# A change to a kernel

A Trainium2 kernel in raw Bass. Each change is traced through the code before it is run; then its result is given, and at the end why.

## The inputs

From the reference program:

~~~python
D_MODEL = 1024
BATCH = 1
SEQ = 4096
DEPTH = 1
DEC_BATCH = 1
DEC_SEQ = 32
PAST_LEN = 4096
CHUNK = 64
D_MIX = D_MODEL
D_A = D_MIX // 2
D_B = D_MIX - D_A
CONV_A = 3
CONV_B = 31
RMS_EPS = 1e-6
LN_EPS = 1e-5
D_IN = 4 * D_A + 3 * D_B
SPLITS = [D_A, 2 * D_A, 3 * D_A, 4 * D_A, 4 * D_A + D_B, 4 * D_A + 2 * D_B]
kernel_name = "hybrid_shortconv_conformerconv_stream_step"
_drawn_inputs = setup_inputs
def setup_inputs(seed: int = 0) -> dict:
    key = jax.random.key(seed)
    ks = jax.random.split(key, 14)
    f32 = jnp.float32
    return {
        "x_prompt": jax.random.normal(ks[0], (BATCH, SEQ, D_MODEL), f32),
        "x_sample": jax.random.normal(ks[1], (DEC_BATCH, DEC_SEQ, D_MODEL), f32),
        "state_conv_a": jax.random.normal(ks[2], (DEPTH, DEC_BATCH, CONV_A - 1, D_A), f32),
        "state_conv_b": 0.5 * jax.random.normal(ks[3], (DEPTH, DEC_BATCH, CONV_B - 1, D_B), f32),
        "norm_g": 1.0 + 0.02 * jax.random.normal(ks[4], (DEPTH, D_MODEL), f32),
        "w_in": jax.random.normal(ks[5], (DEPTH, D_MODEL, D_IN), f32) * D_MODEL ** -0.5,
        "conv_a_w": jax.random.normal(ks[6], (DEPTH, CONV_A, D_A), f32) * CONV_A ** -0.5,
        "conv_b_w": jax.random.normal(ks[7], (DEPTH, CONV_B, D_B), f32) * CONV_B ** -0.5,
        "conv_b_bias": 0.02 * jax.random.normal(ks[8], (DEPTH, D_B), f32),
        "ln_b_g": 1.0 + 0.02 * jax.random.normal(ks[9], (DEPTH, D_B), f32),
        "ln_b_b": 0.02 * jax.random.normal(ks[10], (DEPTH, D_B), f32),
        "w_out": jax.random.normal(ks[11], (DEPTH, D_MIX, D_MODEL), f32) * D_MIX ** -0.5,
        "final_norm_g": 1.0 + 0.02 * jax.random.normal(ks[12], (D_MODEL,), f32),
    }
def setup_inputs(seed=0):
    import zlib
    import numpy as np
    out = dict(_drawn_inputs(seed))
    spreads = {}
    factors = {'conv_b_bias': 6.37, 'ln_b_g': 8.0, 'ln_b_b': 8.0, 'final_norm_g': 2.888}
    for name, (base, spread) in spreads.items():
        noise = np.random.default_rng([zlib.crc32(name.encode()), seed]).standard_normal(out[name].shape)
        drawn = base * np.exp(spread * noise) if base else spread * noise
        out[name] = __import__('jax').numpy.asarray(drawn.astype(out[name].dtype))
    for name, factor in factors.items():
        out[name] = (out[name] * factor).astype(out[name].dtype)
    return out
~~~

## The kernel

This version passes the check below. Parts that the changes do not touch are left out, as marked.

~~~python
import concourse.bass as bass
from concourse import mybir
from contextlib import ExitStack
F32 = mybir.dt.float32
F32R = mybir.dt.float32r
I32 = mybir.dt.int32
ALU = mybir.AluOpType
ACT = mybir.ActivationFunctionType
P = 128
D = 1024
KC = D // P
DA = 512
JT = DA // P
# ... lines 14 to 16 left out
RMS_EPS, LN_EPS = 1e-6, 1e-5
RMS_SCALE = D ** -0.5
PASSES = 2
BLOCKS = 9
TB = 460
# ... lines 22 to 28 stand in the diff
UH0 = UW - (HA + SAMPLE + HA + TB - P0)
ACCW = VW - HB
AC0 = ACCW - TB
TILES = [("g", 0), ("a", 0), ("g", 1), ("a", 1), ("zb", 0), ("zb", 1), ("h", 0), ("c", 0),
         ("b", 0), ("z", 0), ("h", 1), ("c", 1), ("b", 1), ("z", 1)]
SECTION = {"h": 0, "b": 1, "c": 2, "z": 3, "a": 4, "g": 5, "zb": 6}
# ... lines 35 to 41 stand in the diff
def splits_at(p, i, m):
    if not isinstance(i, int):
# ... lines 44 to 56 left out
    if _k < len(_b):
        TAPS.append(_b[_k])
# ... lines 59 to 67 stand in the diff
LN_OPS = 17
SAMPLE_ROWS = SEQ // P
RSQRT_SEED = 1597463007.0
def build_program(nc, A):
    ctx = ExitStack()
    with ctx:
        def sb(name, shape, dt=F32, scope=ctx):
            return scope.enter_context(nc.sbuf_tensor(name, shape, dt))
        def sb_two(name, shape, scope=ctx):
            with ExitStack() as short:
                split = sb(name, shape, F32R, short)
            return split, sb(f"{name}_f32", shape, F32, scope)
        def sem(name):
            return ctx.enter_context(nc.semaphore(name))
# ... lines 82 to 90 stand in the diff
        bias_b = sb("conv_b_bias_sb", [P, JT])
        wa = sb("conv_a_taps", [P, JT, KA])
        hist_b = sb("hist_b", [P, JT, HB])
        hist_a = sb("hist_a", [P, JT, HA])
        ln_g = sb("ln_g", [P, JT])
# ... lines 96 to 109 stand in the diff
        acc = sb("conv_b_acc", [P, 2, ACCW], F32, early)
        szb = sb("szb", [P, TB], F32, early)
        ca = sb("conv_a_acc", [P, TB], F32, early)
# ... lines 113 to 117 left out
        ta = sb("ln_tmp_a", [P, 2, OB])
        tb = sb("ln_tmp_b", [P, 2, OB])
        mix2, mix2_f32 = sb_two("mixed_1", [P, 2, 2 * JT, OB])
        def slot(m):
            t, n = (W, m) if m < 12 else (W2, m - 12)
            return t[:, n * SLOT:n * SLOT + D], t[:, n * SLOT + D:(n + 1) * SLOT]
        mix1, mix1_f32 = (t[:, 8 * SLOT:12 * SLOT].rearrange("p (l e t) -> p l e t", l=2, t=OB)
                          for t in (W, W_f32))
# ... lines 126 to 154 stand in the diff
        w_scaled = sem("w_scaled")
        w_hi = sem("w_hi")
        w_lo = sem("w_lo")
        projected = sem("projected")
        act_evac = sem("act_evacuated")
# ... lines 160 to 162 left out
        gated = sem("gated_steps")
# ... lines 164 to 174 left out
        ln_mean = sem("ln_mean")
        ln_sq = sem("ln_squares")
        ln_var = sem("ln_var")
# ... lines 178 to 184 left out
        h_sumsq = sem("h_sumsq")
        h_ms = sem("h_mean_square")
        h_rstd = sem("h_rstd")
        y_done = sem("y_done")
        y_out = [sem(f"y_out_{s}") for s in range(2)]
        def need(eng, s, value):
            if not (isinstance(value, int) and value <= 0):
                eng.wait_ge(s, value)
        def v_count(p, i, j):
            return 20 * p + 2 * (j + 1) if first(i) else 20 * p + 3 + 2 * i + j
        STEP = {"u": (2, 1), "taps": (5, 4), "b": (7, 5), "out": (9, 6)}
        def gated_count(p, i, j, what, back=0):
# ... lines 197 to 220 stand in the diff
        def ln_cols(L):
            return S0 if is_last(L) else P0 + L * OB
# ... lines 223 to 242 left out
        block = ctx.enter_context(nc.Block())
        @block.sync
        def _(sp):
            chan = lambda t: t.rearrange("(j p) k -> p j k", p=P)
            consts = [(wb[:, :, :], chan(A["conv_b_w"])), (wa[:, :, :], chan(A["conv_a_w"])),
# ... lines 248 to 271 stand in the diff
                if p < PASSES:
                    k, j = TILES[m]
                    src = A["w_in"][SECTION[k] * JT + 2 * p + j]
                else:
                    src = A["w_out"][P * m:P * (m + 1), :]
                sp.dma_start(raw[:, c % 2, :], src).then_inc(w_in_s[c % 2], 16)
            def spill(dram, p, j, nj=1):
                return dram[P * (2 * p + j):P * (2 * p + j + nj), :].rearrange("(j p) t -> p j t", p=P)
            def store_conv(p, i, n):
                sp.wait_ge(taps_done, NT * n + NT)
                dst = spill(conv_d, p, 0, 2)
# ... lines 283 to 299 left out
            def load_cb(L, s):
# ... lines 301 to 303 left out
                src = conv_d.rearrange("(j p) t -> p j t", p=P)[:, :, bass.ds(ln_cols(L), w)]
                sp.dma_start(cb[s][:, :, 0:w], src).then_inc(cb_in[s], 16)
            def load_mix(L, s):
# ... lines 307 to 309 left out
                for at, dram, arrived in ((0, outa_d, oa_in), (JT, zb_d, zt_in)):
                    if isinstance(L, int) and L == 0:
                        sp.wait_ge(projected, M * LAST + (9 if at == 0 else 10))
# ... lines 313 to 326 stand in the diff
                        sp.wait_ge(projected, M * LAST)
                        sp.wait_ge(conv_out, 16 * (LAST - 1))
                        sp.wait_ge(conv_out0, 16 * PASSES)
                        load_cb(0, 0)
                    if m == 3 and last(n):
                        load_cb(1, 1)
                        sp.dma_start(fgain[:, :], A["final_norm_g"].to_broadcast([P, D])).then_inc(fg_in, 16)
                    if m == AT["z", 0] and last(n):
                        sp.wait_ge(zb_out, 32 * (LAST + 1))
                        sp.wait_ge(outa_out, 32 * LAST)
                        load_mix(0, 0)
                    if m in (AT["zb", 0], AT["zb", 1]):
                        store_zb(p, i, n, m - AT["zb", 0])
                    if m in (AT["z", 0], AT["z", 1]):
                        store_outa(p, i, n, int(m == AT["z", 1]))
                if first(i):
                    store_states(p, i, "sample")
# ... lines 344 to 367 stand in the diff
                return A[f"{name}_prompt"][bass.ds(P * R, P), :]
            def load_residual(R, s, rows):
                need(sp, h_done, R - 1)
                src = rows_of(R, "x")
                sp.dma_start(raw[0:rows, s, :], src).then_inc(res_in[s], 16)
# ... lines 373 to 375 left out
            def step(L, s):
                if more(L, 2):
                    load_cb(L + 2, s)
                for r, (R, rs, rows) in enumerate(row_tiles(L)):
                    if not is_last(L):
                        sample = isinstance(R, int) and R + 1 == SAMPLE_ROWS
# ... lines 382 to 390 left out
            sp.wait_ge(conv_out, 16 * (LAST + 1))
            sp.wait_ge(state_out, 64 * PASSES)
            run_steps(sp, step)
            sp.wait_ge(y_out[0], 16 * (SEQ // P // 2 + 1))
# ... lines 395 to 414 stand in the diff
                w = raw[:, c % 2, :].rearrange("p (k c) -> p k c", k=KC)
                pool.tensor_tensor(w, w, gain[:, :].unsqueeze(2).to_broadcast([P, KC, P]),
                                   ALU.mult).then_inc(w_scaled, 1)
            def weight_low(m):
                c = M * PASSES + m
                pool.wait_ge(w_hi, c + 1)
                hi, lo = slot(m)
                pool.tensor_tensor(lo, raw[:, c % 2, :], hi.bitcast(F32), ALU.subtract).then_inc(w_lo, 1)
# ... lines 423 to 436 left out
            def proj_block(p, i, n, q):
                for m in range(-1, M):
                    w = splits_at(p, i, m + 1)
                    if w and w[0] < PASSES:
                        scale_w(*w)
# ... lines 442 to 471 stand in the diff
                        sums(L + 2, s)
# ... lines 473 to 499 stand in the diff
                    act.wait_ge(w_scaled, c + 1)
                else:
                    act.wait_ge(w_in_s[c % 2], 16 * (c // 2 + 1))
                if p:
                    act.wait_ge(projected, M * (BLOCKS * p - 1) + m + 1)
                act.activation(slot(m)[0], raw[:, c % 2, :], ACT.Copy).then_inc(w_hi, 1)
            def evacuate(p, i, n, q, m):
# ... lines 507 to 516 stand in the diff
                elif kind == "zb":
                    need(act, zb_out, 32 * n + 16 * j)
                    act.activation(szb[:, :], bank, ACT.Silu).then_inc(act_evac, 1)
                elif kind == "h":
                    if j == 0:
                        act.wait_ge(v_ready, v_count(p, i, 0))
                    else:
                        act.wait_ge(gated, gated_count(p, i, 0, "u"))
                    act.activation(tmp[:, 0, :], bank, ACT.Copy).then_inc(act_evac, 1)
                else:
                    if j == 0:
                        act.wait_ge(v_ready, v_count(p, i, 1))
# ... lines 529 to 537 stand in the diff
                if isinstance(L, int) and L == 0:
                    act.wait_ge(projected, M * LAST + 11)
                act.activation(MIX[s][:, 1, 0:JT, 0:w], MIX_F32[s][:, 0, 0:JT, 0:w],
                               ACT.Copy).then_inc(a_hi, 1)
# ... lines 542 to 547 left out
            def silus(L, s):
                w = ln_width(L)
                act.wait_ge(ln, ln_event(L, 15))
                for j in range(JT):
                    act.activation(cb[s][:, j, 0:w], cb[s][:, j, 0:w], ACT.Silu, scale=ln_g[:, j:j + 1],
                                   bias=ln_b[:, j:j + 1]).then_inc(ln_silu, 1)
# ... lines 554 to 561 left out
            def proj_block(p, i, n, q):
                for m in range(-1, M):
                    w = splits_at(p, i, m)
                    if w:
                        weight_high(*w)
                    if m in ACT_TILES:
                        evacuate(p, i, n, q, m)
# ... lines 569 to 584 stand in the diff
            def row_square(R, s, rows):
                act.wait_ge(h_done, R + 1)
                act.activation(out_pair(s)[0:rows, :], hrow[0:rows, s, :], ACT.Square, scale=RMS_SCALE,
                               accum_out=ssq[0:rows, s:s + 1]).then_inc(h_sumsq, 1)
            def step(L, s):
# ... lines 590 to 593 left out
                    if more(L, 1) and r < 3:
                        (mixed_a_high, silus, mixed_b_high)[r](L + 1, 1 - s)
# ... lines 596 to 606 stand in the diff
                hi, lo = slot(m)
                dve.tensor_tensor(lo, raw[:, c % 2, :], hi.bitcast(F32), ALU.subtract).then_inc(w_lo, 1)
# ... lines 609 to 622 left out
            def make_v(p, i, n, q, j):
                if j == 0:
# ... lines 625 to 631 stand in the diff
                                      ALU.mult).then_inc(v_ready, 1)
            def tap(p, i, n, x):
                j, k = TAPS[x]
                a, w = (0, ACCW) if first(i) else (AC0, TB)
                window, dst = v[:, j, a + k:a + k + w], acc[:, j, a:a + w]
                jj = 2 * p + j
                if k == 0:
# ... lines 639 to 643 left out
                    dve.tensor_scalar(dst, window, wb[:, jj, 0:1], bias_b[:, jj:jj + 1], ALU.mult,
                                      ALU.add).then_inc(taps_done, 1)
                else:
                    dve.wait_ge(taps_done, NT * n + TAP_AT[j, k - 1] + 1)
                    dve.scalar_tensor_tensor(dst, window, wb[:, jj, k:k + 1], dst, ALU.mult,
                                             ALU.add).then_inc(taps_done, 1)
# ... lines 650 to 656 stand in the diff
                    dve.tensor_tensor(u[:, j, at:at + w], ps[:, bank, c:c + w], tmp[:, 0, c:c + w],
                                      ALU.mult).then_inc(gated, 1)
                jj = 2 * p + j
                for k in range(KA):
                    dve.wait_ge(gated, gated_count(p, i, j, "taps", back=KA - k))
# ... lines 662 to 664 left out
                    else:
                        dve.scalar_tensor_tensor(ca[:, :], u[:, j, k:k + TB], wa[:, jj, k:k + 1],
                                                 ca[:, :], ALU.mult, ALU.add).then_inc(gated, 1)
            def halves(i):
                return [(UH0, S0, SAMPLE), (P0, P0, TB - P0)] if first(i) else [(0, 0, TB)]
# ... lines 670 to 676 stand in the diff
            def gate_z(p, i, n, q, j):
                dve.wait_ge(act_evac, 8 * n + (6 if j == 0 else 8))
                dve.wait_ge(gated, gated_count(p, i, j, "b"))
                for a, c, w in halves(i):
                    dve.tensor_tensor(tmp[:, 1, c:c + w], ca[:, a:a + w], tmp[:, 1, c:c + w],
                                      ALU.mult).then_inc(gated, 1)
# ... lines 683 to 689 stand in the diff
                instruction().then_inc(ln, 1)
# ... lines 691 to 697 stand in the diff
                dve.wait_ge(ln_sq, 2 * L + 2)
                chained(L, 2, lambda: dve.tensor_tensor(tb[:, :, 0:w], tb[:, :, 0:w], ta[:, :, 0:w], ALU.add))
# ... lines 700 to 706 stand in the diff
                                                        ALU.mult, ALU.add))
                for k in range(3):
# ... lines 709 to 726 left out
            def proj_block(p, i, n, q):
                done = 0
                stops = tap_stops_last if last(n) else TAP_STOPS
                window_edges(p, i, n)
                for m in range(M):
                    w = splits_at(p, i, m)
                    if w and w[0] < PASSES:
                        weight_low(*w)
                    if last(n):
                        for what in first_ln.get(m, []):
                            what(0, 0)
                    if m in serve:
                        serve[m][0](p, i, n, q, serve[m][1])
# ... lines 740 to 762 stand in the diff
            run_blocks(dve, proj_block)
            def add_residual(R, s, rows):
                dve.wait_ge(out_done, R + 1)
                dve.wait_ge(res_in[s], 8 * (R - s) + 16)
# ... lines 767 to 773 left out
            def step(L, s):
# ... lines 775 to 797 left out
                    finish_rows(*tiles[3])
            dve.wait_ge(fg_in, 16)
# ... lines 800 to 822 stand in the diff
                kind, j = TILES[b]
                if m < PROJ_BANKS:
# ... lines 825 to 831 stand in the diff
                    pe.wait_ge(v_ready, v_count(p, i, j))
                else:
# ... lines 834 to 863 stand in the diff
                pe.wait_ge(ln, ln_event(L, LN_OPS))
                need(pe, h_sumsq, R - 1)
                mx = MIX[s]
                for half_d in range(2):
                    cols = slice(512 * half_d, 512 * half_d + 512)
                    terms = []
                    for e in range(KC):
                        hi, lo = slot(e)
                        terms.append((mx[:, 1, e, P * r:P * (r + 1)], mx[:, 0, e, P * r:P * (r + 1)],
                                      hi[:, cols], lo[:, cols]))
                    mm = split_product(ps[:, 2 * rs + half_d, :], terms)
                mm.then_inc(out_done, 1)
            def step(L, s):
                n1 = not is_last(L)
                if n1:
                    mean(L + 1)
                for r, (R, rs, _) in enumerate(row_tiles(L)):
# ... lines 881 to 888 stand in the diff
    import numpy as _np
# ... lines 890 to 892 left out
    c = _np.ascontiguousarray
# ... lines 894 to 901 stand in the diff
        "norm_g": by_tile(g["norm_g"][0]),
        "w_in": c(g["w_in"][0].reshape(KC, P, n_tiles, P).transpose(2, 1, 0, 3)).reshape(n_tiles, P, D),
# ... lines 904 to 917 left out
    A, feed = {}, {}
    for name, a in arrays.items():
        feed[f"in_{name}"] = a
        A[name] = nc.dram_tensor(f"in_{name}", a.shape, _mybir.dt.from_np(a.dtype), kind="ExternalInput").ap()
    for name, shape in outs.items():
        A[name] = nc.dram_tensor(f"out_{name}", shape, F32, kind="ExternalOutput").ap()
# ... lines 924 to 928 left out
~~~

## The check

Each version is built for the chip and then run in the instruction-level simulator with its race detector on. The run must end, and the outputs must be finite and agree with the reference within bounds. A version can fail by a data race, a semaphore race, a deadlock, NaN or inf, wrong values, a read of memory that it has not written, or a refusal by the build. The simulator fills memory that was never written with NaN and refuses most reads of bytes that still belong to an earlier tile.

## Change 1, to the kernel above

~~~diff
--- before.py
+++ after.py
@@ -22,7 +22,8 @@
 PAD = BLOCKS * TB - SEQ - SAMPLE
 S0, P0 = PAD, PAD + SAMPLE
 TOK = BLOCKS * TB
-ROWS = [P, P, P, TB - 3 * P]
+STAT_COLS = 4
+STAT_ROWS = TB // STAT_COLS
 VW = HB + SAMPLE + HB + (TB - P0)
 VH = VW - TB - HB
 UW = HA + TB
@@ -35,7 +36,8 @@
 M = len(TILES)
 AT = {t: m for m, t in enumerate(TILES)}
 ACT_TILES = [m for m, (k, _) in enumerate(TILES) if k in ("g", "zb", "h", "z")]
-PROJ_BANKS = 4
+PROJ_BANKS = 7
+STAT_BANK = 7
 SLOT = 2 * D
 LEAD = 3
 EARLY = 8
@@ -59,9 +61,12 @@
 NT = len(TAPS)
 TAP_AT = {t: x for x, t in enumerate(TAPS)}
 TAP_STOPS = {1: 13, 3: 28, 5: 39, 8: 45, 9: 57, 12: NT}
-RSTD_AT = {-1: (0,), 1: (1,), 5: (2,), 6: (3,)}
-LOAD_X_AT = {-1: (0, 1), 3: (2,), 5: (3,)}
-TRANSPOSE_AT = {3: 0, 5: 1, 9: 2, 11: 3}
+SQUARE_AT = {0: 0, 1: 1}
+RSTD_AT = 4
+SCALE_AT = {6: 0, 7: 1}
+HIGH_AT = {8: 0, 10: 1}
+LOW_AT = {9: 0, 11: 1}
+HALF = KC // 2
 OB = 512
 RT = OB // P
 OBLOCKS = SEQ // OB
@@ -82,9 +87,9 @@
         conv_d = nc.dram_tensor("conv_spill", [DA, TOK], F32).ap()
         zb_d = nc.dram_tensor("zb_spill", [DA, TOK], F32).ap()
         outa_d = nc.dram_tensor("outa_spill", [DA, TOK], F32).ap()
+        rstd_d = nc.dram_tensor("rstd_spill", [1, BLOCKS * P * STAT_COLS], F32).ap()
         W, W_f32 = sb_two("w_split", [P, 12 * SLOT])
         raw = sb("w_raw", [P, 2, D])
-        ident = sb("ident", [P, P])
         mean_w = sb("mean_w", [P, P])
         gain = sb("gain", [P, KC])
         wb = sb("conv_b_taps", [P, JT, KB])
@@ -96,14 +101,19 @@
         ln_b = sb("ln_b", [P, JT])
         minus_half = sb("minus_half", [P, 1])
         eps = sb("rms_eps", [P, 1])
-        ssq = sb("row_mean_sq", [P, 4])
-        mean_sq = sb("row_mean_sq_eps", [P, 4])
-        rstd = sb("rstd", [P, 4])
+        ones = sb("ones", [P, 1])
+        x_var = sb("x_mean_square_eps", [P, STAT_COLS])
+        x_rs = sb("x_rstd_columns", [P, STAT_COLS])
+        ssq = sb("row_mean_sq", [P, 2])
+        mean_sq = sb("row_mean_sq_eps", [P, 2])
+        rstd = sb("rstd", [P, 2])
         early = ExitStack()
-        xT0 = sb("xT0", [P, 2, KC, TB], F32R, early)
-        xrow = sb("x_rows", [P, 2, D], F32, early)
-        W2, W2_f32 = sb_two("w_split_2", [P, 2 * SLOT], early)
-        xT = [xT0, sb("xT1", [P, 2, KC, TB], F32R, early)]
+        xT0, xT0_f32 = sb_two("xT0", [P, 2, KC, TB], early)
+        spread = sb("rstd_spread", [P, TB], F32, early)
+        sb("early_gap", [P, 4 * OB - TB], F32, early)
+        W2 = sb("w_split_2", [P, 2 * SLOT], F32R, early)
+        xT1, xT1_f32 = sb_two("xT1", [P, 2, KC, TB], early)
+        xT, xT_f32 = [xT0, xT1], [xT0_f32, xT1_f32]
         v = sb("v", [P, 2, VW], F32, early)
         u = sb("u", [P, 2, UW], F32, early)
         tmp = sb("gates", [P, 2, TB], F32, early)
@@ -126,29 +136,26 @@
         MIX = [mix1, mix2[:, :, :, :]]
         MIX_F32 = [mix1_f32, mix2_f32[:, :, :, :]]
         ps = ctx.enter_context(nc.psum_tensor("ps", [P, 8, 512], F32))
-        def starts(N):
-            return isinstance(N, int) and N == 0
-        def banks(N, r):
-            b = 2 * (r % 2) + (0 if starts(N) and r >= 2 else 4)
-            return ps[:, b:b + 2, :]
-        def turned(N, r):
-            return banks(N, r).rearrange("p b (c t) -> p (b c) t", t=P)
-        def rows_at(N, r):
-            if starts(N) and r >= 2:
-                return W2_f32[:, D * (r - 2):D * (r - 1)]
-            return xrow[:, r % 2, :]
+        def x_stats(N):
+            if isinstance(N, int) and N == 0:
+                return ps[0:STAT_ROWS, 0:STAT_COLS, 0]
+            return ps[0:STAT_ROWS, STAT_BANK, 0:STAT_COLS]
+        def half_of(q, h, part):
+            return xT_f32[q][:, part, HALF * h:HALF * (h + 1), :]
         def out_pair(s):
             return ps[:, 2 * s:2 * s + 2, :].rearrange("p b t -> p (b t)")
         const_in = sem("const_in")
         ready0 = sem("pool_consts_ready")
         gain_in = sem("norm_g_in")
-        x_in = [sem(f"x_rows_in_{s}") for s in range(2)]
-        x_in0 = [sem(f"x_rows_in_first_{r}") for r in (2, 3)]
-        x_sumsq = sem("x_sumsq")
-        x_ms = sem("x_mean_square")
+        x_in = [sem(f"xT_in_{h}") for h in range(2)]
+        x_sq = sem("x_squares")
+        x_sum = sem("x_squares_summed")
+        x_stat = sem("x_mean_square")
+        x_ms = sem("x_mean_square_eps")
         x_rstd = sem("x_rstd")
+        x_rstd_out = sem("x_rstd_out")
+        x_spread = sem("x_rstd_spread")
         x_scaled = sem("x_scaled")
-        x_turned = sem("x_turned")
         x_hi = sem("x_hi")
         x_lo = sem("x_lo")
         w_in_s = [sem(f"w_raw_in_{s}") for s in range(2)]
@@ -197,24 +204,27 @@
             if first(i):
                 return 114 * p + 9 * j + STEP[what][0] - back
             return 114 * p + 6 + 12 * i + 6 * j + STEP[what][1] - back
-        def gated_count_before(p, i, what):
+        def gated_count_before(p, i, j, what):
             if first(i):
-                return gated_count(p - 1, BLOCKS - 1, 1, what) if p else 0
-            return 114 * p + 12 * i + STEP[what][1]
+                return gated_count(p - 1, BLOCKS - 1, j, what) if p else 0
+            return 114 * p + 12 * i - 6 + 6 * j + STEP[what][1]
         def edge_count(p, i):
             return 21 * p + 5 if first(i) else 21 * p + 5 + 2 * i
         def first(i):
             return isinstance(i, int) and i == 0
-        def run_blocks(eng, block):
+        def run_blocks(eng, block, peeled=1):
             for p in range(PASSES):
-                block(p, 0, BLOCKS * p, p)
-                pairs = (BLOCKS - 1) // 2 - 1
+                pairs = (BLOCKS - peeled) // 2 - 1
+                for i in range(peeled):
+                    block(p, i, i + BLOCKS * p, (BLOCKS * p + i) % 2)
                 with eng.Fori(0, pairs) as it:
                     for o in range(2):
-                        i = 2 * it + (1 + o)
-                        block(p, i, i + BLOCKS * p, (BLOCKS * p + 1 + o) % 2)
-                for i in range(1 + 2 * pairs, BLOCKS):
+                        i = 2 * it + (peeled + o)
+                        block(p, i, i + BLOCKS * p, (BLOCKS * p + peeled + o) % 2)
+                for i in range(peeled + 2 * pairs, BLOCKS):
                     block(p, i, i + BLOCKS * p, (BLOCKS * p + i) % 2)
+        def following(p, i):
+            return (p + 1, 0) if isinstance(i, int) and i == BLOCKS - 1 else (p, i + 1)
         LAST = PASSES * BLOCKS - 1
         def last(n):
             return isinstance(n, int) and n == LAST
@@ -248,24 +258,20 @@
                       (hist_b[:, :, :], chan(A["state_conv_b"])), (hist_a[:, :, :], chan(A["state_conv_a"])),
                       (bias_b[:, :], A["conv_b_bias"]),
                       (ln_g[:, :], A["ln_b_g"]), (ln_b[:, :], A["ln_b_b"])]
-            def load_x(N, i, r):
-                s = r % 2
-                if starts(N) and r >= 2:
-                    src = A["x_prompt"][P * r - P0:P * r - P0 + ROWS[r], :]
-                    sp.dma_start(rows_at(N, r)[0:ROWS[r], :], src).then_inc(x_in0[r - 2], 16)
-                    return
-                need(sp, x_turned, 4 * N + r - 1)
-                if r == 0:
-                    cuts = [0, S0, P0, P]
-                    for a, b in zip(cuts, cuts[1:]):
-                        if first(i) and a < P0:
-                            src = A["x_sample"][0:b - a, :]
-                        else:
-                            src = A["x_prompt"][bass.ds(TB * i - P0 + a, b - a), :]
-                        sp.dma_start(xrow[a:b, s, :], src).then_inc(x_in[s], 16)
+            def load_x(i, q, h):
+                src = A["xT"][i, :, h]
+                sp.dma_start(half_of(q, h, 1), src.rearrange("p (k t) -> p k t", t=TB)).then_inc(x_in[h], 16)
+            def spread_rstd(p, i, N):
+                columns = bass.ds(P * STAT_COLS * i, TB)
+                if p == 0:
+                    sp.wait_ge(x_rstd, N + 1)
+                    dst = rstd_d[0, columns].rearrange("(r c) -> r c", c=STAT_COLS)
+                    sp.dma_start(dst, x_rs[0:STAT_ROWS, :]).then_inc(x_rstd_out, 16)
+                    sp.wait_ge(x_rstd_out, 16 * (N + 1))
                 else:
-                    src = A["x_prompt"][bass.ds(TB * i - P0 + P * r, ROWS[r]), :]
-                    sp.dma_start(xrow[0:ROWS[r], s, :], src).then_inc(x_in[s], 16)
+                    sp.wait_ge(x_scaled, 2 * N)
+                sp.dma_start(spread[:, :], rstd_d[:, columns].to_broadcast([P, TB])
+                             ).then_inc(x_spread, 16)
             def load_w(p, m):
                 c = M * p + m
                 need(sp, w_lo, c - 1)
@@ -313,14 +319,17 @@
                     src = dram.rearrange("(j p) t -> p j t", p=P)[:, :, bass.ds(ln_cols(L), w)]
                     sp.dma_start(MIX_F32[s][:, 0, at:at + JT, 0:w], src).then_inc(arrived[s], 16)
             def proj_block(p, i, n, q):
-                nxt = i + 1 if not isinstance(i, int) else (i + 1) % BLOCKS
+                nxt = following(p, i)
                 for m in range(-1, M):
                     w = splits_at(p, i, m + 1)
                     if w:
                         load_w(*w)
-                    if m in LOAD_X_AT and not last(n):
-                        for r in LOAD_X_AT[m]:
-                            load_x(n + 1, nxt, r)
+                    if m == -1 and not last(n):
+                        need(sp, projected, M * n)
+                        for h in range(2):
+                            load_x(nxt[1], 1 - q, h)
+                    if m == RSTD_AT and not last(n):
+                        spread_rstd(*nxt, n + 1)
                     if m == 1 and not first(i):
                         store_conv(p, i - 1, n - 1)
                     if m == -1 and last(n):
@@ -344,24 +353,16 @@
                 if isinstance(i, int) and i == BLOCKS - 1:
                     store_states(p, i, "prompt")
                     store_conv(p, i, n)
-            def blocks():
-                for p in range(PASSES):
-                    proj_block(p, 0, BLOCKS * p, None)
-                    proj_block(p, 1, BLOCKS * p + 1, None)
-                    with sp.Fori(2, BLOCKS - 1) as i:
-                        proj_block(p, i, i + BLOCKS * p, None)
-                    proj_block(p, BLOCKS - 1, BLOCKS * p + BLOCKS - 1, None)
             load_x(0, 0, 0)
             load_w(0, 0)
             load_x(0, 0, 1)
             sp.dma_start(gain[:, :], A["norm_g"]).then_inc(gain_in, 16)
-            load_x(0, 0, 2)
-            load_x(0, 0, 3)
             load_w(0, 1)
             for dst, src in consts:
                 sp.dma_start(dst, src).then_inc(const_in, 16)
+            spread_rstd(0, 0, 0)
             load_w(0, 2)
-            blocks()
+            run_blocks(sp, proj_block, peeled=3)
             def rows_of(R, name):
                 if isinstance(R, int) and R == SAMPLE_ROWS:
                     return A[f"{name}_sample"]
@@ -395,20 +396,37 @@
             sp.wait_ge(y_out[1], 16 * (SEQ // P // 2))
         @block.gpsimd
         def _(pool):
-            pool.memset(ident[:, :], 0.0).then_inc(ready0, 1)
+            pool.memset(ones[:, :], 1.0).then_inc(ready0, 1)
+            pool.memset(eps[:, :], RMS_EPS).then_inc(ready0, 1)
+            pool.memset(minus_half[:, :], -0.5).then_inc(ready0, 1)
             pool.memset(mean_w[:, :], 1.0 / DA).then_inc(ready0, 1)
-            pool.memset(minus_half[:, :], -0.5).then_inc(ready0, 1)
-            pool.memset(eps[:, :], RMS_EPS).then_inc(ready0, 1)
             pool.wait_ge(ready0, 4)
-            pool.affine_select(out=ident[:, :], in_=ident[:, :], compare_op=ALU.not_equal, fill=1.0,
-                               base=0, pattern=[[-1, P]], channel_multiplier=1).then_inc(ready0, 1)
-            def row_rstd(r, rows, sumsq, ms, done, count):
-                pool.wait_ge(sumsq, count)
+            def row_rstd(r, rows, count):
+                pool.wait_ge(h_sumsq, count)
                 pool.tensor_tensor(mean_sq[0:rows, r:r + 1], ssq[0:rows, r:r + 1], eps[0:rows, :],
-                                   ALU.add).then_inc(ms, 1)
-                pool.wait_ge(ms, count)
+                                   ALU.add).then_inc(h_ms, 1)
+                pool.wait_ge(h_ms, count)
                 pool.tensor_tensor(rstd[0:rows, r:r + 1], mean_sq[0:rows, r:r + 1],
-                                   minus_half[0:rows, :], ALU.pow).then_inc(done, 1)
+                                   minus_half[0:rows, :], ALU.pow).then_inc(h_rstd, 1)
+            def x_sums(N, q):
+                pool.wait_ge(x_sq, 2 * N + 2)
+                for step, k in enumerate((4, 2, 1)):
+                    if step:
+                        pool.wait_ge(x_sum, 3 * (N - 1) + step)
+                    sq = xT_f32[q][:, 0]
+                    pool.tensor_tensor(sq[:, 0:k], sq[:, 0:k], sq[:, k:2 * k], ALU.add).then_inc(x_sum, 1)
+            def x_row_rstd(N):
+                pool.wait_ge(x_ms, N + 1)
+                need(pool, x_rstd_out, 16 * N)
+                pool.tensor_tensor(x_rs[0:STAT_ROWS, :], x_var[0:STAT_ROWS, :],
+                                   minus_half[0:STAT_ROWS, :].to_broadcast([STAT_ROWS, STAT_COLS]),
+                                   ALU.pow).then_inc(x_rstd, 1)
+            def x_scale(N, q, h):
+                pool.wait_ge(x_in[h], 16 * (N + 1))
+                pool.wait_ge(x_spread, 16 * (N + 1))
+                raw_x = half_of(q, h, 1)
+                pool.tensor_tensor(raw_x, raw_x, spread[:, :].unsqueeze(1).to_broadcast([P, HALF, TB]),
+                                   ALU.mult).then_inc(x_scaled, 1)
             def scale_w(p, m):
                 c = M * p + m
                 pool.wait_ge(w_in_s[c % 2], 16 * (c // 2 + 1))
@@ -442,30 +460,29 @@
                     w = splits_at(p, i, m)
                     if w and w[0] == PASSES:
                         weight_low(w[1])
-                    if m in RSTD_AT and not last(n):
-                        for r in RSTD_AT[m]:
-                            row_rstd(r, ROWS[r], x_sumsq, x_ms, x_rstd, 4 * n + 5 + r)
+                    if not last(n):
+                        if m == 1 and following(p, i)[0] == 0:
+                            x_sums(n + 1, 1 - q)
+                        if m == RSTD_AT and following(p, i)[0] == 0:
+                            x_row_rstd(n + 1)
+                        if m in SCALE_AT:
+                            x_scale(n + 1, 1 - q, SCALE_AT[m])
                     if last(n) and m == 1:
                         sums(0, 0)
                     if last(n) and m == M - 4:
                         sums(1, 1)
                     if last(n) and m == M - 2:
                         a_low(0, 0)
-            row_rstd(0, P, x_sumsq, x_ms, x_rstd, 1)
-            row_rstd(1, P, x_sumsq, x_ms, x_rstd, 2)
-            row_rstd(2, P, x_sumsq, x_ms, x_rstd, 3)
             pool.wait_ge(gain_in, 16)
-            row_rstd(3, ROWS[3], x_sumsq, x_ms, x_rstd, 4)
-            for m in range(LEAD):
-                scale_w(0, m)
-            for p in range(PASSES):
-                proj_block(p, 0, BLOCKS * p, None)
-                with pool.Fori(1, BLOCKS - 1) as i:
-                    proj_block(p, i, i + BLOCKS * p, None)
-                proj_block(p, BLOCKS - 1, BLOCKS * p + BLOCKS - 1, None)
+            scale_w(0, 0)
+            x_row_rstd(0)
+            scale_w(0, 1)
+            x_scale(0, 0, 1)
+            scale_w(0, 2)
+            run_blocks(pool, proj_block)
             def step(L, s):
                 for r, (R, rs, rows) in enumerate(row_tiles(L)):
-                    row_rstd(rs, rows, h_sumsq, h_ms, h_rstd, R + 1)
+                    row_rstd(rs, rows, R + 1)
                     if r == 0 and more(L, 1):
                         a_low(L + 1, 1 - s)
                     if r == 2 and more(L, 2):
@@ -473,27 +490,17 @@
             run_steps(pool, step)
         @block.scalar
         def _(act):
-            def square(N, r):
-                s, rows = r % 2, ROWS[r]
-                if starts(N):
-                    act.wait_ge(x_in[r] if r < 2 else x_in0[r - 2], 48 if r == 0 else 16)
-                else:
-                    act.wait_ge(x_in[s], (64 if s == 0 else 32) * N + {0: 32, 1: 0, 2: 48, 3: 16}[r])
-                    act.wait_ge(x_lo, 4 * N + r - 1)
-                act.activation(banks(N, r)[0:rows, :, :].rearrange("p b t -> p (b t)"),
-                               rows_at(N, r)[0:rows, :], ACT.Square, scale=RMS_SCALE,
-                               accum_out=ssq[0:rows, r:r + 1]).then_inc(x_sumsq, 1)
-            def scale(N, r):
-                s, rows = r % 2, ROWS[r]
-                act.wait_ge(x_rstd, 4 * N + r + 1)
-                act.activation(xrow[0:rows, s, :], xrow[0:rows, s, :], ACT.Copy,
-                               scale=rstd[0:rows, r:r + 1]).then_inc(x_scaled, 1)
-            def high(N, r, q):
-                if r == 0:
-                    need(act, projected, M * (N - 1))
-                act.wait_ge(x_turned, 4 * N + r + 1)
-                act.activation(xT[q][:, 0, :, P * r:P * r + ROWS[r]], turned(N, r)[:, :, 0:ROWS[r]],
-                               ACT.Copy).then_inc(x_hi, 1)
+            def square(N, q, h):
+                act.wait_ge(x_in[h], 16 * (N + 1))
+                act.activation(half_of(q, h, 0), half_of(q, h, 1), ACT.Square,
+                               scale=RMS_SCALE).then_inc(x_sq, 1)
+            def x_mean_square(N):
+                act.wait_ge(x_stat, N + 1)
+                act.activation(x_var[0:STAT_ROWS, :], x_stats(N), ACT.Identity,
+                               bias=eps[0:STAT_ROWS, :]).then_inc(x_ms, 1)
+            def high(N, q, h):
+                act.wait_ge(x_scaled, 2 * N + h + 1)
+                act.activation(xT[q][:, 0, HALF * h:HALF * (h + 1), :], half_of(q, h, 1), ACT.Copy).then_inc(x_hi, 1)
             def weight_high(p, m):
                 c = M * p + m
                 if p < PASSES:
@@ -507,10 +514,10 @@
                 kind, j = TILES[m]
                 e = ACT_TILES.index(m)
                 act.wait_ge(projected, M * n + m + 1)
-                bank = ps[:, (2 * q + m) % PROJ_BANKS, 0:TB]
+                bank = ps[:, m % PROJ_BANKS, 0:TB]
                 if kind == "g":
                     if j == 0:
-                        need(act, gated, gated_count_before(p, i, "u"))
+                        need(act, gated, gated_count_before(p, i, 1, "u"))
                     else:
                         need(act, outa_out, 32 * n)
                     act.activation(tmp[:, j, :], bank, ACT.Sigmoid).then_inc(act_evac, 1)
@@ -529,9 +536,6 @@
                     else:
                         act.wait_ge(outa_out, 32 * n + 16)
                     act.activation(tmp[:, 1, :], bank, ACT.Silu).then_inc(act_evac, 1)
-            extras = {-1: [(square, 0)], 0: [(scale, 0), (square, 1)], 2: [(scale, 1)], 3: [(high, 0)],
-                      5: [(high, 1), (square, 2)], 6: [(scale, 2), (square, 3)], 7: [(scale, 3)],
-                      9: [(high, 2)], 11: [(high, 3)]}
             def mixed_a_high(L, s):
                 w = ln_width(L)
                 act.wait_ge(oa_in[s], 8 * (L - s) + 16)
@@ -569,16 +573,21 @@
                     if last(n):
                         for what in first_ln.get(m, []):
                             what(0, 0)
-                    else:
-                        for what, r in extras.get(m, []):
-                            what(n + 1, r, (q + 1) % 2) if what is high else what(n + 1, r)
-            for r in range(4):
-                square(0, r)
+                        continue
+                    nxt = following(p, i)
+                    if m in SQUARE_AT and nxt[0] == 0:
+                        square(n + 1, 1 - q, SQUARE_AT[m])
+                    if m == RSTD_AT and nxt[0] == 0:
+                        x_mean_square(n + 1)
+                    if m in HIGH_AT:
+                        high(n + 1, 1 - q, HIGH_AT[m])
+            act.wait_ge(ready0, 4)
+            square(0, 0, 0)
+            weight_high(0, 0)
+            square(0, 0, 1)
+            x_mean_square(0)
             high(0, 0, 0)
-            high(0, 1, 0)
-            weight_high(0, 0)
-            high(0, 2, 0)
-            high(0, 3, 0)
+            high(0, 0, 1)
             weight_high(0, 1)
             weight_high(0, 2)
             run_blocks(act, proj_block)
@@ -596,11 +605,11 @@
             run_steps(act, step)
         @block.vector
         def _(dve):
-            def low(N, r, q):
-                dve.wait_ge(x_hi, 4 * N + r + 1)
-                cols = slice(P * r, P * r + ROWS[r])
-                dve.tensor_tensor(xT[q][:, 1, :, cols], turned(N, r)[:, :, 0:ROWS[r]],
-                                  xT[q][:, 0, :, cols].bitcast(F32), ALU.subtract).then_inc(x_lo, 1)
+            def low(N, q, h):
+                dve.wait_ge(x_hi, 2 * N + h + 1)
+                chunks = slice(HALF * h, HALF * (h + 1))
+                dve.tensor_tensor(xT[q][:, 1, chunks, :], half_of(q, h, 1),
+                                  xT[q][:, 0, chunks, :].bitcast(F32), ALU.subtract).then_inc(x_lo, 1)
             def weight_low(p, m):
                 c = M * p + m
                 dve.wait_ge(w_hi, c + 1)
@@ -625,7 +634,7 @@
                     dve.wait_ge(edges, edge_count(p, i))
                 dve.wait_ge(act_evac, 8 * n + 1 + j)
                 dve.wait_ge(projected, M * n + AT["a", j] + 1)
-                bank = (2 * q + AT["a", j]) % PROJ_BANKS
+                bank = AT["a", j] % PROJ_BANKS
                 parts = [(HB, S0, SAMPLE), (VH + HB + P0, P0, TB - P0)] if first(i) else [(VH + HB, 0, TB)]
                 for at, c, w in parts:
                     dve.tensor_tensor(v[:, j, at:at + w], ps[:, bank, c:c + w], tmp[:, j, c:c + w],
@@ -650,7 +659,7 @@
             def conv_a(p, i, n, q, j):
                 dve.wait_ge(act_evac, 8 * n + (5 if j == 0 else 7))
                 dve.wait_ge(projected, M * n + AT["c", j] + 1)
-                bank = (2 * q + AT["c", j]) % PROJ_BANKS
+                bank = AT["c", j] % PROJ_BANKS
                 parts = [(UH0 + HA, S0, SAMPLE), (HA + P0, P0, TB - P0)] if first(i) else [(HA, 0, TB)]
                 need(dve, gated, gated_count(p, i, j, "u", back=len(parts)))
                 for at, c, w in parts:
@@ -670,7 +679,7 @@
             def gate_b(p, i, n, q, j):
                 dve.wait_ge(projected, M * n + AT["b", j] + 1)
                 dve.wait_ge(gated, gated_count(p, i, j, "taps"))
-                bank = (2 * q + AT["b", j]) % PROJ_BANKS
+                bank = AT["b", j] % PROJ_BANKS
                 for a, c, w in halves(i):
                     dve.tensor_tensor(ca[:, a:a + w], ps[:, bank, c:c + w], ca[:, a:a + w],
                                       ALU.mult).then_inc(gated, 1)
@@ -683,7 +692,6 @@
             serve = {AT["a", 0]: (make_v, 0), AT["a", 1]: (make_v, 1), AT["c", 0]: (conv_a, 0),
                      AT["b", 0]: (gate_b, 0), AT["z", 0]: (gate_z, 0), AT["c", 1]: (conv_a, 1),
                      AT["b", 1]: (gate_b, 1), AT["z", 1]: (gate_z, 1)}
-            lows = {3: 0, 5: 1, 9: 2, 10: 3}
             tap_stops_last = {1: 8, 3: 14, 4: 20, 5: 26, 6: 34, 7: 38, 8: 42, 10: 50, 11: 54}
             def chained(L, k, instruction):
                 need(dve, ln, ln_event(L, k - 1))
@@ -691,7 +699,7 @@
             def centre(L, s):
                 w = ln_width(L)
                 dve.wait_ge(ln_mean, L + 1)
-                mean = ps[:, 4, 0:w].unsqueeze(1).to_broadcast([P, JT, w])
+                mean = ps[:, STAT_BANK, 0:w].unsqueeze(1).to_broadcast([P, JT, w])
                 chained(L, 1, lambda: dve.tensor_tensor(cb[s][:, :, 0:w], cb[s][:, :, 0:w], mean, ALU.subtract))
             def square_sums(L, s):
                 w = ln_width(L)
@@ -700,7 +708,7 @@
                 chained(L, 3, lambda: dve.tensor_tensor(tb[:, 0, 0:w], tb[:, 0, 0:w], tb[:, 1, 0:w], ALU.add))
             def normalise(L, s):
                 w = ln_width(L)
-                var, y, t = ps[:, 5, 0:w], ta[:, 0, 0:w], ta[:, 1, 0:w]
+                var, y, t = ps[:, STAT_BANK, 0:w], ta[:, 0, 0:w], ta[:, 1, 0:w]
                 dve.wait_ge(ln_var, L + 1)
                 chained(L, 4, lambda: dve.tensor_scalar(y, var, LN_EPS, None, ALU.add))
                 chained(L, 5, lambda: dve.tensor_scalar(y.bitcast(I32), y.bitcast(I32), -0.5, RSQRT_SEED,
@@ -740,23 +748,18 @@
                     for x in range(done, stops.get(m, done)):
                         tap(p, i, n, x)
                     done = max(done, stops.get(m, done))
-                    if m in lows and not last(n):
-                        low(n + 1, lows[m], (q + 1) % 2)
+                    if m in LOW_AT and not last(n):
+                        low(n + 1, 1 - q, LOW_AT[m])
                 if last(n):
                     b_low(0, 0)
                 for x in range(done, NT):
                     tap(p, i, n, x)
-            def scale_first(r):
-                rows = rows_at(0, r)[0:ROWS[r], :]
-                dve.wait_ge(x_rstd, r + 1)
-                dve.tensor_scalar(rows, rows, rstd[0:ROWS[r], r:r + 1], None, ALU.mult).then_inc(x_scaled, 1)
-            for r in range(4):
-                scale_first(r)
+            dve.wait_ge(x_spread, 16)
+            dve.tensor_tensor(half_of(0, 0, 1), half_of(0, 0, 1),
+                              spread[:, :].unsqueeze(1).to_broadcast([P, HALF, TB]), ALU.mult).then_inc(x_scaled, 1)
+            weight_low(0, 0)
             low(0, 0, 0)
-            low(0, 1, 0)
-            weight_low(0, 0)
-            low(0, 2, 0)
-            low(0, 3, 0)
+            low(0, 0, 1)
             weight_low(0, 1)
             weight_low(0, 2)
             dve.wait_ge(const_in, 112)
@@ -800,23 +803,28 @@
             run_steps(dve, step)
         @block.tensor
         def _(pe):
-            def split_product(out, terms):
+            def split_product(out, terms, start=True, stop=True):
                 mm = None
                 for x, (ahi, alo, bhi, blo) in enumerate(terms):
-                    pe.matmul(out, ahi, bhi, start=(x == 0), stop=False)
+                    pe.matmul(out, ahi, bhi, start=(start and x == 0), stop=False)
                     pe.matmul(out, ahi, blo, start=False, stop=False)
-                    mm = pe.matmul(out, alo, bhi, start=False, stop=(x == len(terms) - 1))
+                    mm = pe.matmul(out, alo, bhi, start=False, stop=(stop and x == len(terms) - 1))
                 return mm
-            def transposes(N, r):
-                rows = ROWS[r]
-                pe.wait_ge(x_scaled, 4 * N + r + 1)
-                for k in range(KC):
-                    mm = pe.transpose(turned(N, r)[:, k, 0:rows], rows_at(N, r)[0:rows, P * k:P * (k + 1)],
-                                      ident[0:rows, 0:rows])
-                mm.then_inc(x_turned, 1)
+            def x_statistics(N, q):
+                if isinstance(N, int) and N == 0:
+                    chunks, s, counts = range(KC), x_sq, [N + k // HALF + 1 for k in range(KC)]
+                else:
+                    chunks, s, counts = [0], x_sum, [3 * N]
+                sq = xT_f32[q][:, 0].rearrange("p k (r c) -> p k c r", c=STAT_COLS)
+                for k, count in zip(chunks, counts):
+                    if k % HALF == 0:
+                        pe.wait_ge(s, count)
+                    for c in range(STAT_COLS):
+                        mm = pe.matmul(x_stats(N)[:, c:c + 1],
+                                       sq[:, k, c, :], ones[:, :],
+                                       start=(k == 0), stop=(k == chunks[-1]))
+                mm.then_inc(x_stat, 1)
             def project(p, i, n, q, m):
-                if m == 0:
-                    pe.wait_ge(x_lo, 4 * n + 4)
                 if first(i):
                     pe.wait_ge(w_lo, M * p + m + 1)
                 b = (m - PROJ_BANKS) % M
@@ -825,7 +833,7 @@
                     if b in ACT_TILES:
                         need(pe, act_evac, 8 * (n - 1) + ACT_TILES.index(b) + 1)
                     else:
-                        need(pe, gated, gated_count_before(p, i, "u" if kind == "c" else "b"))
+                        need(pe, gated, gated_count_before(p, i, j, "u" if kind == "c" else "b"))
                 elif b in ACT_TILES:
                     pe.wait_ge(act_evac, 8 * n + ACT_TILES.index(b) + 1)
                 elif kind == "a":
@@ -834,30 +842,33 @@
                     pe.wait_ge(gated, gated_count(p, i, j, "u" if kind == "c" else "b"))
                 hi, lo = slot(m)
                 x = xT[q]
-                split_product(ps[:, (2 * q + m) % PROJ_BANKS, 0:TB],
-                              [(hi[:, P * k:P * (k + 1)], lo[:, P * k:P * (k + 1)], x[:, 0, k, :], x[:, 1, k, :])
-                               for k in range(KC)]).then_inc(projected, 1)
+                for h in range(2):
+                    if m == 0:
+                        pe.wait_ge(x_lo, 2 * n + h + 1)
+                    mm = split_product(ps[:, m % PROJ_BANKS, 0:TB],
+                                       [(hi[:, P * k:P * (k + 1)], lo[:, P * k:P * (k + 1)], x[:, 0, k, :], x[:, 1, k, :])
+                                        for k in range(HALF * h, HALF * (h + 1))], h == 0, h == 1)
+                mm.then_inc(projected, 1)
             def channel_mean(L, dst, src, done):
                 w = ln_width(L)
                 pe.matmul(dst[:, 0:w], mean_w[:, :], src[:, 0:w], start=True, stop=True).then_inc(done, 1)
             def mean(L):
                 pe.wait_ge(ln_sum, 2 * L + 2)
-                channel_mean(L, ps[:, 4, :], ta[:, 0, :], ln_mean)
+                channel_mean(L, ps[:, STAT_BANK, :], ta[:, 0, :], ln_mean)
             def var(L):
                 pe.wait_ge(ln, ln_event(L, 3))
-                channel_mean(L, ps[:, 5, :], tb[:, 0, :], ln_var)
+                channel_mean(L, ps[:, STAT_BANK, :], tb[:, 0, :], ln_var)
             def proj_block(p, i, n, q):
                 for m in range(M):
-                    if m in TRANSPOSE_AT and not last(n):
-                        transposes(n + 1, TRANSPOSE_AT[m])
+                    if m == RSTD_AT and not last(n) and following(p, i)[0] == 0:
+                        x_statistics(n + 1, 1 - q)
                     if last(n) and m == LN_AT["centre"]:
                         mean(0)
                     if last(n) and m == LN_AT["normalise"]:
                         var(0)
                     project(p, i, n, q, m)
-            pe.wait_ge(ready0, 5)
-            for r in range(4):
-                transposes(0, r)
+            pe.wait_ge(ready0, 4)
+            x_statistics(0, 0)
             run_blocks(pe, proj_block)
             def rows_out(L, s, r, R, rs):
                 pe.wait_ge(a_lo, L + 1)
@@ -881,8 +892,8 @@
                     rows_out(L, s, r, R, rs)
                     if n1 and r == 0:
                         var(L + 1)
-            pe.wait_ge(act_evac, 8 * (LAST + 1))
-            pe.wait_ge(gated, gated_count(1, BLOCKS - 1, 1, "b"))
+            pe.wait_ge(act_evac, 8 * LAST + ACT_TILES.index(AT["h", 1]) + 1)
+            pe.wait_ge(gated, gated_count(1, BLOCKS - 1, 0, "b"))
             pe.wait_ge(w_lo, M * PASSES + KC)
             run_steps(pe, step)
 def kernel(**inputs):
@@ -894,8 +905,12 @@
     g = {k: _np.asarray(a) for k, a in inputs.items()}
     n_tiles = g["w_in"].shape[2] // P
     by_tile = lambda a: c(a.reshape(-1, P).T)
+    sample = g["x_sample"][0]
+    rows = _np.concatenate([sample[:PAD], sample, g["x_prompt"][0]])
+    x_blocks = c(rows.reshape(BLOCKS, TB, 2, HALF, P).transpose(0, 4, 2, 3, 1)).reshape(BLOCKS, P, 2, HALF * TB)
     arrays = {
         "x_prompt": c(g["x_prompt"][0]),
+        "xT": x_blocks,
         "x_sample": c(g["x_sample"][0]),
         "state_conv_a": c(g["state_conv_a"][0, 0].T),
         "state_conv_b": c(g["state_conv_b"][0, 0].T),
~~~

### Trace

1. The diff, in order.
- Constants: `ROWS` gives way to `STAT_COLS = 4`, `STAT_ROWS = 115`; `PROJ_BANKS` goes 4 to 7, and `STAT_BANK = 7` is new. The stage tables are replaced.
- Memory: `ident`, `xrow` and `W2_f32` go. `rstd_d`, `ones`, `x_var`, `x_rs`, `spread`, `early_gap` and f32 views of `xT` come.
- Semaphores: `x_in`, `x_sq`, `x_sum`, `x_stat`, `x_ms`, `x_rstd`, `x_rstd_out`, `x_spread`, `x_scaled`, with new counts for `x_hi`, `x_lo`.
- `gated_count_before` takes `j`; `run_blocks` takes `peeled`; `following` is new.
- SP: loads pre-transposed halves and spreads rstd through DRAM.
- Pool: sums squares, takes rstd, scales. ACT: squares, adds eps, makes the high part. DVE: new `low`, the first scaling, unrotated banks.
- PE: statistics matmuls replace transposes; `project` runs in two halves; LN mean and var share bank 7; final waits change.
- Host: `xT` is built.

2. Space. `xrow` was 2*1024*4 = 8192 bytes per partition. `spread` is 460*4 = 1840 and `early_gap` is (2048-460)*4 = 6352, together 8192. `ident` frees 512 and the small columns add little. The total shrinks, and the f32 views reuse the bytes of the F32R names. This closes.

3. Statistics shapes. `sq[:, k, c, :]` is a [128, 115] stationary operand, `ones` is [128, 1], and the output is [115, 1]. For N=0, `ps[0:STAT_ROWS, 0:STAT_COLS, 0]` puts column c in bank c, so can a start flag wipe another column's sum? The four accumulation groups lie in four banks, and the Trainium skill's PSUM page bounds a clear to one bank. For N>=1 all four columns are in bank 7, but each is a single matmul with start and stop, and only bits are cleared, not data. Both cases close.

4. Projection banks. Tile m uses bank m%7, and 14%7 = 0, so no rotation is needed. For m=0..6 the former user is tile m+7 of block n-1: c0, b0, z0, h1, c1, b1, z1. For m=7..13 it is tile m-7 of the same block. With i=5, `114 * p + 12 * i - 6 + 6 * j` equals `gated_count(p, 4, j, ...)`, which is 114p + 6 + 48 + 6j. With i=1 the predecessor has the longer first-block counts: for b1 the wait is 17 where 16 is needed, and for b0 it is 11 where 7 is needed. These over-wait but stay within that block's 18, which need no later PE tile. This closes.

5. Loop shape. With peeled=3, pairs is 6//2-1 = 2, covering blocks 3..6, then 7 and 8. With peeled=1, pairs is 3, covering 1..6, then 7 and 8. The parity (9p+peeled+o)%2 equals the parity of n each time. This closes.

6. Steady state. In block n SP waits `projected` >= 14n, then loads x(n+1) into part 1 of `xT[1 - q]`, last read by block n-1. ACT squares into part 0 after `x_in`. In pass 0 Pool sums in place, with `x_sum` reaching 3 for N=1, and PE waits 3*N = 3 before statistics at m=4. Could `high` overwrite squares that PE still reads? It waits `x_scaled`, which follows `x_spread`, `x_rstd`, `x_ms` and `x_stat`. Could `spread` be overwritten while block n's scaling reads it? In pass 0 the new DMA follows `x_stat` for n+1, issued on PE after project(n,0), which waited for `x_lo` of both halves of n. In pass 1 SP waits `x_scaled` >= 2N. Both close.

7. Startup, for a hang. SP loads x half 0, w0, x half 1, gain, w1 and the constants, then waits `x_rstd` >= 1. ACT squares half 0, needs `w_scaled` 1 from Pool's `scale_w(0, 0)`, squares half 1, then awaits PE's `x_stat`. PE needs `x_sq` 1 and 2, and `ready0` 4. Pool then takes rstd, and SP spills and spreads it. `load_w(0, 2)` needs `w_lo` 1, which DVE gives after the spread. No cycle appears.

8. Startup, `x_scaled`. DVE runs:
`dve.wait_ge(x_spread, 16)`, then scales `half_of(0, 0, 1)`, which is q=0, h=0, part 1, with `.then_inc(x_scaled, 1)`.
Pool runs `scale_w(0, 1)` and then `x_scale(0, 0, 1)`, which is N=0, q=0, h=1. It waits `x_in[1]` >= 16 and `x_spread` >= 16, scales half 1, and also does `.then_inc(x_scaled, 1)`.
ACT runs `high(0, 0, 0)`, which waits `act.wait_ge(x_scaled, 2 * N + h + 1)` = 1, and reads half 0. Then `high(0, 0, 1)` waits 2.
Is the increment that lifts `x_scaled` from 0 to 1 bound to be DVE's?

9. A possible order between them: Pool's waits name `x_in[1]`, `x_spread`, and for `scale_w(0, 1)` the load of w1. None follows DVE's scaling. DVE's wait names only `x_spread`. Both become ready on the same DMA completion and run on separate engines. `load_w(0, 1)` needs `w_lo` >= 0, which `need` skips, so w1 does not wait for DVE either. The Trainium skill's overview says that engines run independently and synchronize only through semaphores, and no semaphore joins these two. Value 1 may therefore mean half 1 is scaled while half 0 is still being written. ACT would then read half 0 while DVE writes it. That Pool may usually be later, by its extra weight multiply or by its slower two-input speed, is timing and not an order. The suspicion stands: different increments can meet this wait.

10. Is the same fault in the later blocks? There both halves are scaled by Pool, h=0 at m=6 and h=1 at m=7, so one engine raises the count in program order. Block 1's increments follow `x_in` and `x_spread` of N=1. The fault is confined to block 0, and `high(0, 0, 1)` at count 2 covers both increments.

11. Other places, briefly. `w_lo` is also raised by DVE and by Pool, but Pool's tiles start with the output weights, whose high part waits `projected` of the last block, after PE has waited for `w_lo` 28. That is ordered. The mean and var sharing bank 7 needs `normalise(L)`'s read of the variance before `mean(L + 1)`; the lines that decide it are left out, and that place comes much later. The final waits cover banks 0 to 3, held by c0, b0, z0 and h1: `act_evac` through h1 and `gated` through b0 suffice.

12. Ranking. The fault in steps 8 and 9 comes before the first projection and is present in the synchronization on every schedule. A data race on half 0 is its consequence, possible only when Pool is first. Build legality, space and startup progress showed no fault. The forecast is a semaphore race on `x_scaled`, at ACT's wait for value 1 in `high(0, 0, 0)`.

Verdict before the run: it fails with a semaphore race (chance of passing: 6 in 100).

### Result

The version failed with a semaphore race.

~~~text
SemaphoreRace: Activation (I-1303) waits for semaphore $112 x_scaled >= 1, which can be met by DVE (I-2100) (incremented it to 1) and also by Pool (I-867) (incremented it to 2): on hardware the wait may pass after either.
~~~

## Trying a fix

Steps 8 and 9 found it: I-1303 is the wait in `high(0, 0, 0)` for `x_scaled` >= 1, I-2100 is DVE's half 0, and I-867 is Pool's `x_scale(0, 0, 1)`. Pool's increment must follow DVE's; one wait before it supplies that and keeps every count.

~~~diff
--- before.py
+++ after.py
@@ -478,4 +478,5 @@
             x_row_rstd(0)
             scale_w(0, 1)
+            pool.wait_ge(x_scaled, 1)
             x_scale(0, 0, 1)
             scale_w(0, 2)
~~~

Pool's increment to 2 now comes after DVE's increment to 1, so only DVE can meet ACT's first wait. DVE's scaling waits only for `x_spread`, which Pool's `x_rstd` has already released, so no cycle forms. No count or space changes. What remains is a second fault that the first hid: the shared bank 7, whose order rests on left-out lines, or the reuse of `x_in` across blocks, which `store_outa` likely orders. Chance of passing: 82 in 100.

The patched version passed the check.

The run confirms that the one added wait removes the race and that no second fault shows in the check; the patched version was not run on a chip. The patch cures the fault but orders more than the data need: the two scalings touch different halves, and the startup overlap of DVE's with Pool's is given up. Later blocks are scaled on Pool alone and need no such wait. The remarks on bank 7 and `store_outa` were guesses at left-out lines.

## Why change 1 failed

An increment that a wait does not count is safe when it is ordered after the wait or after the increments that the wait counted; Pool's was ordered after neither. The message reports that the wait may pass after either increment, and the Trainium skill's overview says that engines synchronize only through semaphores. Before the change DVE alone raised `x_scaled` for block 0, in `scale_first`, so its count followed one engine's program order. A chip could be harmed: with Pool first, ACT can read half 0 before or while DVE writes it.

The trace in hindsight. The forecast was right, and steps 8 and 9 decided it. The recounts hold: 1840 + 6352 = 8192 bytes, waits of 17 against 16 and 11 against 7 in step 4, and `w_lo` 28 in step 11. The first result settles the doubt at `x_scaled`. Step 11 left the order between `normalise(L)` and `mean(L + 1)` open on left-out lines; the first result does not reach it, and the patched version shares bank 7 too, so the check accepts it there.

To carry over. When a change splits a stage between two engines that increment one semaphore, check for every wait value whether the increments needed to reach it are the only ones that can. If nothing orders the engines, make the second increment wait for the first, at the price of their overlap, or give each engine its own semaphore and recount all waits on the old one, or let the reader wait for the count that needs both increments.
